# A change to a kernel

A Trainium2 kernel in Tile for eight cores. Each change is traced through the code before it is run; then its result is given, and at the end why.

## The inputs

From the reference program:

~~~python
D_MODEL = 1024
BATCH = 1
SEQ = 1024
DEPTH = 1
CHUNK = 64
NORM_EPS = 1e-6
NEG_INF = -1e30
SWA_HEADS = 8
SWA_KV_HEADS = 2
SWA_HEAD_DIM = 64
SWA_WINDOW = 128
SWA_WINDOW_CHUNKS = SWA_WINDOW // CHUNK
DIFF_HEADS = 4
DIFF_HEAD_DIM = 64
DIFF_Q_BLOCK = 128
A_Q = SWA_HEADS * SWA_HEAD_DIM
A_KV = SWA_KV_HEADS * SWA_HEAD_DIM
B_QK = DIFF_HEADS * 2 * DIFF_HEAD_DIM
B_V = DIFF_HEADS * 2 * DIFF_HEAD_DIM
N_BRANCHES = 2
GATE_W = N_BRANCHES * D_MODEL
SPLIT_WIDTHS = (A_Q, A_KV, A_KV, B_QK, B_QK, B_V, GATE_W)
IN_WIDTH = sum(SPLIT_WIDTHS)
PEER_HEADS = 8
PEER_N_KEYS = 128
PEER_EXPERTS = PEER_N_KEYS * PEER_N_KEYS
PEER_QUERY_DIM = 256
PEER_HALF = PEER_QUERY_DIM // 2
PEER_TOPK = 16
PEER_TOKEN_BLOCK = 128
kernel_name = "hybrid_swa_sink_diffattn_peer_block"
_drawn_inputs = setup_float32
def setup_float32(seed: int = 0) -> dict:
    key = jax.random.key(0)
    ks = jax.random.split(key, 18)
    D = D_MODEL
    nrm = lambda k, shape, s: jax.random.normal(k, shape, jnp.float32) * s
    return {
        "x": nrm(ks[0], (BATCH, SEQ, D), 1.0),
        "norm_mix_g": 1.0 + nrm(ks[1], (DEPTH, D), 0.02),
        "w_in": nrm(ks[2], (DEPTH, D, IN_WIDTH), D ** -0.5),
        "gate_bias": nrm(ks[3], (DEPTH, GATE_W), 0.1),
        "sinks": nrm(ks[4], (DEPTH, SWA_HEADS), 0.5),
        "diff_lambda": nrm(ks[5], (DEPTH, 4, DIFF_HEAD_DIM), 0.1),
        "diff_subln_g": 1.0 + nrm(ks[6], (DEPTH, 2 * DIFF_HEAD_DIM), 0.02),
        "w_up_a": nrm(ks[7], (DEPTH, A_Q, D), A_Q ** -0.5),
        "w_up_b": nrm(ks[8], (DEPTH, B_V, D), B_V ** -0.5),
        "w_out": nrm(ks[9], (DEPTH, D, D), D ** -0.5),
        "norm_ffn_g": 1.0 + nrm(ks[10], (DEPTH, D), 0.02),
        "peer_wq": nrm(ks[11], (DEPTH, D, PEER_HEADS * PEER_QUERY_DIM), D ** -0.5),
        "peer_subkeys": nrm(ks[12], (DEPTH, PEER_HEADS, 2, PEER_N_KEYS, PEER_HALF), PEER_HALF ** -0.5),
        "peer_u": nrm(ks[13], (DEPTH, PEER_EXPERTS, D), D ** -0.5),
        "peer_v": nrm(ks[14], (DEPTH, PEER_EXPERTS, D), PEER_HEADS ** -0.5),
        "norm_final_g": 1.0 + nrm(ks[15], (D,), 0.02),
    }
def setup_float32(seed=0):
    import zlib
    import numpy as np
    out = dict(_drawn_inputs(seed))
    spreads = {}
    factors = {'sinks': 6.239, 'diff_subln_g': 3.192, 'norm_final_g': 8.196, 'norm_ffn_g': 3.649}
    for name, (base, spread) in spreads.items():
        noise = np.random.default_rng([zlib.crc32(name.encode()), seed]).standard_normal(out[name].shape)
        drawn = base * np.exp(spread * noise) if base else spread * noise
        out[name] = __import__('jax').numpy.asarray(drawn.astype(out[name].dtype))
    for name, factor in factors.items():
        out[name] = (out[name] * factor).astype(out[name].dtype)
    return out
def setup_inputs():
    return {k: jnp.asarray(v).astype(jnp.bfloat16) for k, v in setup_float32(0).items()}
~~~

## The kernel

This version passes the check below. Parts that the changes do not touch are left out, as marked.

~~~python
# ... lines 1 to 3 stand in the diff
from concourse import mybir
BF = mybir.dt.bfloat16
F32 = mybir.dt.float32
I32 = mybir.dt.int32
ALU = mybir.AluOpType
ACTF = mybir.ActivationFunctionType
AX = mybir.AxisListType
GROUP = [list(range(8))]
EPS = 1e-6
# ... lines 13 to 23 left out
def _core_tables():
    ct = np.zeros((8, 128, 704), np.float32)
    aug = np.zeros((8, 33, 8, 4, 128), np.float32)
    q = np.arange(128)
    for c in range(8):
        s = 2.0 ** -(c + 1)
        k = np.arange(192) - 64
        b = -s * np.abs(q[:, None] - k[None, :])
# ... lines 32 to 48 left out
        aug[c, 2, :, 0, :] = (-d * 128.0 * np.arange(8))[:, None]
# ... lines 50 to 54 left out
    return ct.astype(ml_dtypes.bfloat16), aug.reshape(8, 33, 4096).astype(ml_dtypes.bfloat16)
SEGS = [(0, 0, 16), (1, 16, 8), (2, 24, 5), (3, 29, 4), (4, 33, 3)]
def _shared_tables():
    t = np.zeros((128, 128 + 240), np.float32)
    t[:, :128] = np.eye(128)
    p = np.arange(128)
    t[p, 128 + 112 + p % 16] = 1.0
    code = []
    for r1 in range(16):
        for r2 in range(16):
            if (r1 + 1) * (r2 + 1) <= 16:
                code.append(r1 * 16 + r2)
    assert len(code) == 50
    code = np.tile(np.array(code, np.int32), 8)
    return t.astype(ml_dtypes.bfloat16), np.broadcast_to(code, (128, 400)).copy()
def kernel(tc, ins, outs):
    nc = tc.nc
    ct_np, aug_np = _core_tables()
    sh_np, code_np = _shared_tables()
    ct_d = nc.inline_tensor(ct_np, name="core_tab")
# ... lines 75 to 80 stand in the diff
        tc.sbuf_pool(name="one", bufs=1) as one,
        tc.psum_pool(name="ps", bufs=8) as psp,
    ):
        def ps(name="ps"):
            return psp.tile([128, 512], F32, name=name, tag="ps")
        def psb(name="psb"):
            return psp.tile([128, 1024], BF, name=name, tag="ps")
        def send(cc, sem, out, in_, **kw):
            cc.remote_dma_broadcast_einops(out, in_, remote_sem=sem, **kw)
            cc.wait_inc(sem, 16, acquire=[out])
        def rsqrt(out, ss, scale, n, tag, p0=0, p1=128):
            v = one.tile([128, n], F32, name=tag + "_v")[p0:p1]
# ... lines 93 to 111 stand in the diff
            oR = fr.tile([128, 8, 192], BF, name="oR")
# ... lines 113 to 124 stand in the diff
                uv = ins["peer_u"][0].rearrange("(c p) d -> p c d", p=128)
                urs = {}
# ... lines 127 to 134 stand in the diff
                D.dma_start(out=ct[:], in_=ct_d[bass.ds(pid, 1), :, :].rearrange("a p n -> (a p) n"))
                sinkb = fr.tile([128, 1], BF, name="sinkb")
                D.dma_start(out=sinkb[:], in_=ins["sinks"][0:1, 0:1].to_broadcast([128, 1]))
                lamp = fr.tile([128, 256], BF, name="lamp")
                D.dma_start(out=lamp[:], in_=ins["diff_lambda"].rearrange("a b c -> a (b c)").to_broadcast([128, 256]))
                gsub = fr.tile([128, 1], BF, name="gsub")
                D.dma_start(out=gsub[:], in_=ins["diff_subln_g"].rearrange("a p -> p a"))
                gbias = fr.tile([128, 16], BF, name="gbias")
                D.dma_start(out=gbias[:], in_=ins["gate_bias"][0].rearrange("(c p) -> p c", p=128))
                wg = fr.tile([128, 8, 2048], BF, name="wg")
                wab = fr.tile([128, 8, 1024], BF, name="wab")
                wua, wub = wab[:, 0:4], wab[:, 4:8]
                wav = ins["w_up_a"][0].rearrange("(k p) n -> p k n", p=128)
                wbv = ins["w_up_b"][0].rearrange("(k p) n -> p k n", p=128)
                wov = ins["w_out"][0].rearrange("(k p) n -> p k n", p=128)
                later = []
                for i in range(8):
                    later.append(lambda i=i: D.dma_start(out=wg[:, :, 256 * i:256 * i + 256], in_=wq3[:, :, 2304 + 256 * i:2560 + 256 * i]))
                for k in range(2):
                    later.append(lambda k=k: D.dma_start(out=wua[:, 2 * k:2 * k + 2], in_=wav[:, 2 * k:2 * k + 2]))
# ... lines 155 to 176 stand in the diff
                        T.transpose(pt[:, k * 128:(k + 1) * 128], urs[i][:, k * 128:(k + 1) * 128], ident)
                    S.copy(uT[:, 0:4, i, :], pt[:, 0:512].rearrange("p (a b) -> p a b", a=4))
                    V.tensor_copy(out=uT[:, 4:8, i, :], in_=pt[:, 512:1024].rearrange("p (a b) -> p a b", a=4))
                    if later:
                        later.pop(0)()
                    if i + 4 < 16:
                        load_u(i + 4)
# ... lines 184 to 188 left out
                V.tensor_tensor(out=lprod[:], in0=lv[:, :, 0], in1=lv[:, :, 1], op=ALU.mult)
                lsum = fr.tile([128, 2], F32, name="lsum")
                V.tensor_reduce(out=lsum[:], in_=lprod[:], axis=AX.X, op=ALU.add)
                lexp = fr.tile([128, 2], F32, name="lexp")
                S.activation(lexp[:], lsum[:], ACTF.Exp)
                nlam = fr.tile([128, 1], F32, name="nlam")
                V.tensor_tensor(out=nlam[:], in0=lexp[:, 1:2], in1=lexp[:, 0:1], op=ALU.subtract)
                V.tensor_scalar(out=nlam[:], in0=nlam[:], scalar1=-0.2, scalar2=None, op0=ALU.add)
                gsub8 = fr.tile([128, 1], F32, name="gsub8")
                V.tensor_scalar(out=gsub8[:], in0=gsub[:], scalar1=0.8, scalar2=None, op0=ALU.mult)
                gbf = fr.tile([128, 16], F32, name="gbf")
# ... lines 200 to 207 stand in the diff
                        T.matmul(p[:], lhsT=wh[:, k, c0:c0 + 128], rhs=XN[:, k // 4, 4 * th:4 * th + 4, k % 4, :], start=(k == 0), stop=(k == 7))
                    pv = p[:].rearrange("p (a c) -> p a c", a=4)
                    S.activation(Tq[0:64, 4 * th:4 * th + 4, sq, :], pv[0:64], ACTF.Copy, scale=0.125)
                    V.tensor_copy(out=Tq[0:64, 4 * th:4 * th + 4, sk, :], in_=pv[64:128])
                def projv(r2):
                    p = ps()
                    for a in range(2):
                        for k in range(8):
                            T.matmul(p[:, a * 192:(a + 1) * 192], lhsT=XN[:, k // 4, 2 * r2 + a, k % 4, :], rhs=wh[:, k, 256:448], start=(k == 0), stop=(k == 7))
                    pv = p[:, 0:384].rearrange("p (a b) -> p a b", a=2)
                    V.tensor_copy(out=Vr[:, 2 * r2:2 * r2 + 2, 0:64], in_=pv[:, :, 0:64])
                    S.copy(Vr[:, 2 * r2:2 * r2 + 2, 65:193], pv[:, :, 64:192])
# ... lines 220 to 225 left out
                wo = fr.tile([128, 8, 1024], BF, name="wo", tag="XN")
                for k in range(4):
                    D.dma_start(out=wo[:, 2 * k:2 * k + 2], in_=wov[:, 2 * k:2 * k + 2])
                D.dma_start(out=wpq[:], in_=ins["peer_wq"][0].rearrange("(k p) n -> p k n", p=128))
                osrc = fr.tile([128, 8, 192], BF, name="osrc")
# ... lines 231 to 241 left out
                def swa_max(ii):
# ... lines 243 to 256 left out
                    sl = slice(2 * ii, 2 * ii + 2)
# ... lines 258 to 287 left out
                def diff_av(i):
# ... lines 289 to 294 left out
                    V.tensor_scalar(out=osrc[:, i, 64:192], in0=po[:, 0:128], scalar1=rc[:], scalar2=None, op0=ALU.mult)
                pws = {}
                def swa_exp(ii):
                    p = ps()
                    for h in range(2):
                        i = 2 * ii + h
                        o = h * 256
                        if i > 0:
                            T.matmul(p[:, o:o + 128], lhsT=Tq[0:97, i - 1, 3, :], rhs=Tq[0:97, i, 2, :], start=True, stop=False)
                            T.matmul(p[:, o:o + 128], lhsT=ident, rhs=ct[:, 320:448], start=False, stop=True)
                        T.matmul(p[:, o + 128:o + 256], lhsT=Tq[0:97, i, 3, :], rhs=Tq[0:97, i, 2, :], start=True, stop=False)
                        T.matmul(p[:, o + 128:o + 256], lhsT=ident, rhs=ct[:, 192:320], start=False, stop=True)
                    pw = pws[ii] = fr2.tile([128, 4, 128], BF, name="pw")
                    o = 1 if ii == 0 else 0
                    S.activation(pw[:, o:4].rearrange("p a b -> p (a b)"), p[:, o * 128:512], ACTF.Exp)
                def swa_av(ii):
                    pw = pws[ii]
                    po = ps()
                    for h in range(2):
                        i = 2 * ii + h
                        o = h * 65
                        if i > 0:
                            T.matmul(po[:, o:o + 65], lhsT=pw[:, 2 * h, :], rhs=Vr[:, i - 1, 0:65], start=True, stop=False)
                        T.matmul(po[:, o:o + 65], lhsT=pw[:, 2 * h + 1, :], rhs=Vr[:, i, 0:65], start=(i == 0), stop=True)
                    pov = po[:, 0:130].rearrange("p (a b) -> p a b", a=2)
                    den = fr2.tile([128, 2], F32, name="den")
# ... lines 321 to 362 stand in the diff
                V.tensor_tensor(out=osq[:], in0=od[:], in1=od[:], op=ALU.mult)
                V.tensor_reduce(out=ssd[:], in_=osq[:], axis=AX.X, op=ALU.add)
                rd = fr.tile([128, 4], F32, name="rd")
                rsqrt(rd[:], ssd[:], 1.0 / 128, 4, "nd")
                odn = fr.tile([128, 4, 128], BF, name="odn")
                V.tensor_tensor(out=odn[:], in0=od[:], in1=rd[:].unsqueeze(2).to_broadcast([128, 4, 128]), op=ALU.mult)
                oaT = fr.tile([128, 4, 128], BF, name="oaT")
                obT = fr.tile([128, 4, 128], BF, name="obT")
                pt = psb()
                for b in range(4):
                    T.transpose(pt[:, b * 128:(b + 1) * 128], oac[:, 2 * b:2 * b + 2, :].rearrange("p a b -> p (a b)"), ident)
                S.copy(oaT[:].rearrange("p a b -> p (a b)"), pt[:, 0:512])
                mT = fr.tile([128, 8, 128], BF, name="mT")
                def up(w, o, hf):
                    pp = ps()
                    for b in range(4):
                        c0 = (hf * 4 + b) * 128
                        for k in range(4):
                            T.matmul(pp[:, b * 128:(b + 1) * 128], lhsT=w[:, k, c0:c0 + 128], rhs=o[:, k, :], start=(k == 0), stop=(k == 3))
                    return pp
                pas = [up(wua, oaT, hf) for hf in range(2)]
                tas = []
                pt2 = psb()
                for b in range(4):
                    T.transpose(pt2[:, b * 128:(b + 1) * 128], odn[:, b, :], ident)
                V.tensor_scalar(out=obT[:].rearrange("p a b -> p (a b)"), in0=pt2[:, 0:512], scalar1=gsub8[:], scalar2=None, op0=ALU.mult)
                for hf in range(2):
                    ta = fr2.tile([128, 512], BF, name="ta")
                    V.scalar_tensor_tensor(out=ta[:], in0=gT[:, hf * 4:hf * 4 + 4, :].rearrange("p a b -> p (a b)"), scalar=1.0, in1=pas[hf][:], op0=ALU.add, op1=ALU.mult)
                    tas.append(ta)
                for hf in range(2):
                    pb2 = up(wub, obT, hf)
                    tb = fr2.tile([128, 512], BF, name="tb")
                    V.scalar_tensor_tensor(out=tb[:], in0=gT[:, 8 + hf * 4:12 + hf * 4, :].rearrange("p a b -> p (a b)"), scalar=1.0, in1=pb2[:], op0=ALU.add, op1=ALU.mult)
                    V.tensor_tensor(out=mT[:, hf * 4:hf * 4 + 4, :].rearrange("p a b -> p (a b)"), in0=tas[hf][:], in1=tb[:], op=ALU.add)
                ss2 = fr.tile([128, 2], F32, name="ss2")
                for hf in range(2):
                    p = ps()
                    for k in range(8):
                        T.matmul(p[:], lhsT=mT[:, k, :], rhs=wo[:, k, hf * 512:(hf + 1) * 512], start=(k == 0), stop=(k == 7))
                    V.scalar_tensor_tensor(out=x2[:, hf * 512:(hf + 1) * 512], in0=p[:], scalar=0.5, in1=xt[:, hf * 512:(hf + 1) * 512], op0=ALU.mult, op1=ALU.add)
                    S.activation(junk[:, hf * 512:(hf + 1) * 512], x2[:, hf * 512:(hf + 1) * 512], ACTF.Square, accum_out=ss2[:, hf:hf + 1])
# ... lines 405 to 411 stand in the diff
                    V.scalar_tensor_tensor(out=xn2[:, sl], in0=x2[:, sl], scalar=r2[:], in1=gffn[:, sl], op0=ALU.mult, op1=ALU.mult)
                for h in range(2):
                    pt = psb()
                    for k in range(4):
# ... lines 416 to 430 stand in the diff
            tc.sbuf_pool(name="bk3", bufs=3, reuse_waits="tile") as bk3,
        ):
            rR = bk.tile([128, 8, 3, 16], BF, name="rR")
            gds = [bk.tile([128, 8, 256], BF, name=f"gd{j}") for j in range(8)]
            H = bk.tile([128, 16, 1024], BF, name="H")
            iox = bk.tile([128, 128, 8], BF, name="iox")
# ... lines 437 to 448 stand in the diff
                for k in range(8):
# ... lines 450 to 525 stand in the diff
                pt = psb()
                for a in range(3):
# ... lines 528 to 542 stand in the diff
                                T.matmul(p[:, t * 128:(t + 1) * 128], lhsT=o2[:, :, 4 * q + t], rhs=o1[:, :, 4 * q + t], start=True, stop=True)
                            t0 = 8 * hf + 4 * q
                            ov = gs[:, :, :, t0:t0 + 4].rearrange("p s i t -> p t s i")
                            iv = p[:].rearrange("p (t s i) -> p t s i", t=4, s=8)
                            S.copy(ov, iv)
# ... lines 548 to 565 stand in the diff
                    tj = slice(16 * j, 16 * j + 16)
                    g4 = gds[j][:].rearrange("p r (i t) -> p i r t", i=16)
                    A[j] = bk3.tile([128, 16, 8, 16], BF, name="A", tag="ga")
                    V.tensor_tensor(out=A[j][:], in0=H[:].rearrange("p i (r t) -> p i r t", r=8)[:, :, :, tj], in1=g4, op=ALU.mult)
                def expert_out(j):
                    py = [ps(), ps()]
                    for i in range(16):
                        for hf in range(2):
                            T.matmul(py[hf][:], lhsT=A[j][:, i].rearrange("p r t -> p (r t)"), rhs=vt[:, i, 512 * hf:512 * hf + 512], start=(i == 0), stop=(i == 15))
                    ys = bk2.tile([128, 1024], BF, name="ys")
                    S.copy(ys[:, 0:512], py[0][:])
                    V.tensor_copy(out=ys[:, 512:1024], in_=py[1][:])
                    send(cc, cc.sems[j], yrt(j), ys[:], rearrange="R (S p) f -> S (R p) f")
# ... lines 579 to 599 stand in the diff
                        mask(j + 1)
                    expert_out(j)
# ... lines 602 to 604 stand in the diff
~~~

## The check

Each version is built for the chip and then run in the instruction-level simulator with its race detector on. The run must end, and the outputs must be finite and agree with the reference within bounds. A version can fail by a data race, a semaphore race, a deadlock, NaN or inf, wrong values, a read of memory that it has not written, or a refusal by the build. The simulator fills memory that was never written with NaN and refuses most reads of bytes that still belong to an earlier tile. Tile gives a tile its slot at its first write; tiles of one tag take their slots in the order in which the code first writes them, while other ready work may be reordered; a deadlock over slots is found when the kernel is built. The race detector takes semaphore waits and drains, with what follows from them, as order. Queue order serves between TensorE's matmuls and transposes, except in the row-tile case below; on another engine it does not order a compute instruction's write after an earlier compute instruction's read, whatever the distance. It also counts as data races, when nothing orders them, two engines on one PSUM bank and 32-partition quadrant, reads included; two matmuls from different row tiles of one tiling mode into one bank and quadrant; and two Pool instructions in which different Q7 cores both read or both write the same 16 partitions, the cores being counted from each operand's start partition. A wait on an engine's compute instruction covers its earlier compute instructions. Most reads of SBUF or PSUM bytes last written under another tensor's name are refused, padding included.

## Change 1, to the kernel above

~~~diff
--- before.py
+++ after.py
@@ -1,3 +1,4 @@
+import contextlib
 import numpy as np
 import ml_dtypes
 import concourse.bass as bass
@@ -75,6 +76,8 @@
     aug_d = nc.inline_tensor(aug_np, name="aug_tab")
     sh_d = nc.inline_tensor(sh_np, name="shared_tab")
     code_d = nc.inline_tensor(code_np, name="code_tab")
+    p32 = np.arange(128) % 32
+    msum_d = nc.inline_tensor((p32[:, None] == p32[None, :]).astype(np.float32), name="msum_tab")
     V, S, P, T, D = nc.vector, nc.scalar, nc.gpsimd, nc.tensor, nc.sync
     with (
         tc.manual_schedule(),
@@ -93,19 +96,24 @@
             t = one.tile([128, n], F32, name=tag + "_t")[p0:p1]
             V.tensor_scalar(out=v, in0=ss, scalar1=scale, scalar2=EPS, op0=ALU.mult, op1=ALU.add)
             V.tensor_scalar(out=out.bitcast(I32), in0=v.bitcast(I32), scalar1=-0.5, scalar2=1597463007.0, op0=ALU.mult, op1=ALU.add)
-            for _ in range(3):
-                V.tensor_tensor(out=t, in0=out, in1=out, op=ALU.mult)
-                V.tensor_tensor(out=t, in0=t, in1=v, op=ALU.mult)
+            for _ in range(2):
+                if n == 1:
+                    V.scalar_tensor_tensor(out=t, in0=out, scalar=v, in1=out, op0=ALU.mult, op1=ALU.mult)
+                else:
+                    V.tensor_tensor(out=t, in0=out, in1=out, op=ALU.mult)
+                    V.tensor_tensor(out=t, in0=t, in1=v, op=ALU.mult)
                 V.tensor_scalar(out=t, in0=t, scalar1=-0.5, scalar2=1.5, op0=ALU.mult, op1=ALU.add)
                 V.tensor_tensor(out=out, in0=out, in1=t, op=ALU.mult)
+        def warm(n, src):
+            pt = psb()
+            for i in range(n):
+                T.transpose(pt[:, 128 * (i % 8):128 * (i % 8) + 128], src, ident)
         sh = one.tile([128, 368], BF, name="sh")
         ident = sh[:, 0:128]
         uT = one.tile([128, 8, 16, 128], BF, name="uT", tag="uT")
-        wpq = one.tile([128, 8, 256], BF, name="wpq")
-        skr = one.tile([128, 2, 128], BF, name="skr")
-        skT = one.tile([128, 2, 128], BF, name="skT")
-        x2 = one.tile([128, 1024], F32, name="x2")
-        ssx = one.tile([128, 1], F32, name="ssx")
+        wp = one.tile([128, 8, 256], BF, name="wp")
+        x2q = [one.tile([128, 256], F32, name=f"x2q{q}") for q in range(4)]
+        msum = one.tile([128, 128], F32, name="msum")
         XT = [one.tile([128, 8, 4, 128], BF, name=f"XT{h}", tag=f"XT{h}") for h in range(2)]
         with tc.sbuf_pool(name="fr", bufs=1) as fr, tc.sbuf_pool(name="fr2", bufs=2) as fr2, tc.sbuf_pool(name="fr4", bufs=4) as fr4:
             XN = fr.tile([128, 2, 8, 4, 128], BF, name="XN", tag="XN")
@@ -113,12 +121,12 @@
             with tc.collective(replica_groups=GROUP, shared_outs=[XN[:], oR[:], XT[0][:], XT[1][:]], sems=5) as cc:
                 xt = fr.tile([128, 1024], BF, name="xt")
                 D.dma_start(out=xt[:], in_=ins["x"][0])
-                gmix = fr.tile([128, 1024], BF, name="gmix")
+                gmix = fr.tile([128, 1024], BF, name="gmix", tag="gmix")
                 D.dma_start(out=gmix[:], in_=ins["norm_mix_g"][0:1, :].to_broadcast([128, 1024]))
                 D.dma_start(out=sh[:], in_=sh_d[:, :])
                 pid = nc.sync.partition_id()
                 wq3 = ins["w_in"][0].rearrange("(k p) n -> p k n", p=128)
-                wh = fr.tile([128, 8, 448], BF, name="wh")
+                wh = fr.tile([128, 8, 448], BF, name="wh", tag="wh")
                 for (o, base, n, f) in ((0, 768, 64, 1), (64, 1280, 64, 1), (128, 0, 64, 1), (192, 512, 64, 4), (256, 640, 64, 4), (320, 1792, 128, 2)):
                     r = pid if f == 1 else pid // f
                     D.dma_start(out=wh[:, :, o:o + n], in_=wq3[:, :, base:base + n * 8 // f][:, :, bass.ds(r * n, n)])
@@ -127,8 +135,34 @@
                 def load_u(i):
                     urs[i] = fr4.tile([128, 1024], BF, name="ur")
                     D.dma_start(out=urs[i][:], in_=uv[:, i, :])
+                def hold(ap):
+                    V.memset(ap, 0.0)
+                wpq = fr.tile([128, 8, 256], BF, name="wpq")
+                skr = fr.tile([128, 2, 128], BF, name="skr")
+                x2 = fr.tile([128, 1024], F32, name="x2")
+                ssx = fr.tile([128, 1], F32, name="ssx")
+                junk = fr.tile([128, 1024], BF, name="junk")
+                ss1 = fr.tile([128, 1], F32, name="ss1")
+                S.activation(junk[:], xt[:], ACTF.Square, accum_out=ss1[:])
+                r1 = fr.tile([128, 1], F32, name="r1")
+                rsqrt(r1[:], ss1[:], 1.0 / 1024, 1, "n1")
+                xn = fr.tile([128, 1024], BF, name="xn", tag="xn")
+                xnT = fr.tile([128, 8, 128], BF, name="xnT")
+                for h in range(2):
+                    sl = slice(512 * h, 512 * h + 512)
+                    V.scalar_tensor_tensor(out=xn[:, sl], in0=xt[:, sl], scalar=r1[:], in1=gmix[:, sl], op0=ALU.mult, op1=ALU.mult)
+                for h in range(2):
+                    pt = psb()
+                    for k in range(4):
+                        T.transpose(pt[:, k * 128:(k + 1) * 128], xn[:, (4 * h + k) * 128:(4 * h + k + 1) * 128], ident)
+                    (S.copy if h == 0 else V.tensor_copy)(xnT[:, 4 * h:4 * h + 4].rearrange("p a b -> p (a b)"), pt[:, 0:512])
+                    send(cc, cc.sems[h], XN[:, h].rearrange("p r a b -> p r (a b)"), xnT[:, 4 * h:4 * h + 4].rearrange("p a b -> p (a b)"), repeat="R p f -> S p R f")
                 for i in range(4):
-                    load_u(i)
+                    urs[i] = fr4.tile([128, 1024], BF, name="ur")
+                hold(urs[0][:, 0:1])
+                for i in range(4):
+                    D.dma_start(out=urs[i][:], in_=uv[:, i, :])
+                warm(48, xn[:, 0:128])
                 Tq = fr.tile([128, 8, 4, 128], BF, name="Tq")
                 D.dma_start(out=Tq[64:97].rearrange("p a b c -> p (a b c)"), in_=aug_d[bass.ds(pid, 1), :, :].rearrange("a p n -> (a p) n"))
                 ct = fr.tile([128, 704], BF, name="ct")
@@ -155,22 +189,9 @@
                 for k in range(2):
                     later.append(lambda k=k: D.dma_start(out=wub[:, 2 * k:2 * k + 2], in_=wbv[:, 2 * k:2 * k + 2]))
                 gffn = fr.tile([128, 1024], BF, name="gffn")
+                later.append(lambda: D.dma_start(out=msum[:], in_=msum_d[:, :]))
                 later.append(lambda: D.dma_start(out=skr[:], in_=ins["peer_subkeys"][0, 0].rearrange("p n d -> n p d")))
                 later.append(lambda: D.dma_start(out=gffn[:], in_=ins["norm_ffn_g"][0:1, :].to_broadcast([128, 1024])))
-                junk = fr.tile([128, 1024], BF, name="junk")
-                ss1 = fr.tile([128, 1], F32, name="ss1")
-                S.activation(junk[:], xt[:], ACTF.Square, accum_out=ss1[:])
-                r1 = fr.tile([128, 1], F32, name="r1")
-                rsqrt(r1[:], ss1[:], 1.0 / 1024, 1, "n1")
-                xn = fr.tile([128, 1024], BF, name="xn")
-                xnT = fr.tile([128, 8, 128], BF, name="xnT")
-                V.scalar_tensor_tensor(out=xn[:], in0=xt[:], scalar=r1[:], in1=gmix[:], op0=ALU.mult, op1=ALU.mult)
-                for h in range(2):
-                    pt = psb()
-                    for k in range(4):
-                        T.transpose(pt[:, k * 128:(k + 1) * 128], xn[:, (4 * h + k) * 128:(4 * h + k + 1) * 128], ident)
-                    (V.tensor_copy if h == 0 else S.copy)(xnT[:, 4 * h:4 * h + 4].rearrange("p a b -> p (a b)"), pt[:, 0:512])
-                    send(cc, cc.sems[h], XN[:, h].rearrange("p r a b -> p r (a b)"), xnT[:, 4 * h:4 * h + 4].rearrange("p a b -> p (a b)"), repeat="R p f -> S p R f")
                 def trans_u(i):
                     pt = psb()
                     for k in range(8):
@@ -200,8 +221,6 @@
                 V.tensor_scalar(out=gbf[:], in0=gbias[:], scalar1=0.5, scalar2=None, op0=ALU.mult)
                 sinkf = fr.tile([128, 1], F32, name="sinkf")
                 V.tensor_copy(out=sinkf[:], in_=sinkb[:])
-                for i in range(4):
-                    trans_u(i)
                 def proj(th, c0, sq, sk):
                     p = ps()
                     for k in range(8):
@@ -321,42 +340,53 @@
                     V.tensor_tensor(out=den[:].unsqueeze(2), in0=pov[:, :, 64:65], in1=sexp[:, 2 * ii:2 * ii + 2].unsqueeze(2), op=ALU.add)
                     V.reciprocal(den[:], den[:])
                     V.tensor_tensor(out=osrc[:, 2 * ii:2 * ii + 2, 0:64], in0=pov[:, :, 0:64], in1=den[:].unsqueeze(2).to_broadcast([128, 2, 64]), op=ALU.mult)
+                gT = fr.tile([128, 16, 128], F32, name="gT")
+                def gate(c4):
+                    p = ps()
+                    for k in range(8):
+                        T.matmul(p[:, 0:128], lhsT=wg[:, k, c4 * 128:(c4 + 1) * 128], rhs=xnT[:, k, :], start=(k == 0), stop=(k == 7))
+                    S.activation(gT[:, c4, :], p[:, 0:128], ACTF.Tanh, bias=gbf[:, c4:c4 + 1], scale=0.5)
                 items = []
                 for ii in range(4):
                     items.append((lambda ii=ii: swa_max(ii), lambda ii=ii: put_negmax([(nms[:, 2 * ii + h:2 * ii + h + 1], 2 * ii + h) for h in range(2)], 2), lambda ii=ii: swa_exp(ii), lambda ii=ii: swa_av(ii)))
                 for i in range(8):
                     items.append((lambda i=i: diff_max(i), lambda i=i: put_negmax([(nmd[:, i:i + 1], i)], 0), lambda i=i: diff_exp(i), lambda i=i: diff_av(i)))
                 n = len(items)
-                nu = 4
-                for t in range(n + 4):
+                nu = 0
+                for t in range(n + 3):
                     if t < n:
                         items[t][0]()
+                    if nu < 14:
+                        trans_u(nu)
+                        nu += 1
                     if 0 <= t - 1 < n:
                         items[t - 1][1]()
+                    if t >= 3:
+                        gate(t - 3)
                     if 0 <= t - 2 < n:
                         items[t - 2][2]()
                     if 0 <= t - 3 < n:
                         items[t - 3][3]()
-                    if t % 2 == 1 and nu < 12 and t > 2:
-                        trans_u(nu)
-                        nu += 1
+                send(cc, cc.sems[2], oR[:], osrc[:], rearrange="R p S f -> S p R f")
+                for c4 in range(n, 16):
+                    gate(c4)
                 while later:
                     later.pop(0)()
-                send(cc, cc.sems[2], oR[:], osrc[:], rearrange="R p S f -> S p R f")
-                gT = fr.tile([128, 16, 128], F32, name="gT")
-                for q4 in range(4):
-                    p = ps()
-                    for b in range(4):
-                        c4 = q4 * 4 + b
-                        for k in range(8):
-                            T.matmul(p[:, b * 128:(b + 1) * 128], lhsT=wg[:, k, c4 * 128:(c4 + 1) * 128], rhs=xnT[:, k, :], start=(k == 0), stop=(k == 7))
-                    for b in range(4):
-                        c4 = q4 * 4 + b
-                        S.activation(gT[:, c4, :], p[:, b * 128:(b + 1) * 128], ACTF.Tanh, bias=gbf[:, c4:c4 + 1], scale=0.5)
+                skT = fr.tile([128, 2, 128], BF, name="skT")
+                pt = psb()
+                for b in range(2):
+                    T.transpose(pt[:, b * 128:(b + 1) * 128], skr[:, b, :], ident)
+                V.tensor_copy(out=skT[:].rearrange("p a b -> p (a b)"), in_=pt[:, 0:256])
+                wqT = fr.tile([128, 2, 1024], BF, name="wqT", tag="wh")
+                for b in range(2):
+                    pt = psb()
+                    for k in range(8):
+                        T.transpose(pt[:, k * 128:(k + 1) * 128], wpq[:, k, b * 128:(b + 1) * 128], ident)
+                    S.copy(wqT[:, b, :], pt[:])
                 om = oR[:].rearrange("p (h m) f -> p h m f", m=2)
                 oac = fr.tile([128, 8, 64], BF, name="oac")
                 S.copy(oac[:], oR[:, :, 0:64])
-                od = fr.tile([128, 4, 128], F32, name="od")
+                od = fr.tile([128, 4, 128], F32, name="od", tag="gmix")
                 V.scalar_tensor_tensor(out=od[:], in0=om[:, :, 1, 64:192], scalar=nlam[:], in1=om[:, :, 0, 64:192], op0=ALU.mult, op1=ALU.add)
                 osq = fr.tile([128, 4, 128], F32, name="osq")
                 ssd = fr.tile([128, 4], F32, name="ssd")
@@ -405,7 +435,7 @@
                 V.tensor_tensor(out=ssx[:], in0=ss2[:, 0:1], in1=ss2[:, 1:2], op=ALU.add)
                 r2 = fr.tile([128, 1], F32, name="r2")
                 rsqrt(r2[:], ssx[:], 1.0 / 1024, 1, "n2")
-                xn2 = fr.tile([128, 1024], BF, name="xn2")
+                xn2 = fr.tile([128, 1024], BF, name="xn2", tag="xn")
                 x2T = fr.tile([128, 8, 128], BF, name="x2T")
                 for h in range(2):
                     sl = slice(512 * h, 512 * h + 512)
@@ -416,15 +446,23 @@
                         T.transpose(pt[:, k * 128:(k + 1) * 128], xn2[:, (4 * h + k) * 128:(4 * h + k + 1) * 128], ident)
                     (V.tensor_copy if h == 1 else S.copy)(x2T[:, 4 * h:4 * h + 4].rearrange("p a b -> p (a b)"), pt[:, 0:512])
                     send(cc, cc.sems[3 + h], XT[h][:].rearrange("p r a b -> p r (a b)"), x2T[:, 4 * h:4 * h + 4].rearrange("p a b -> p (a b)"), repeat="R p f -> S p R f")
+                for k2 in range(4):
+                    p = ps()
+                    for a in range(2):
+                        for b in range(2):
+                            k = 2 * k2 + a
+                            T.matmul(p[:, a * 256 + b * 128:a * 256 + b * 128 + 128], lhsT=wqT[:, b, k * 128:(k + 1) * 128], rhs=skT[:, b, :], start=True, stop=True)
+                    V.tensor_copy(out=wp[:, 2 * k2:2 * k2 + 2, :].rearrange("p a b -> p (a b)"), in_=p[:])
                 while nu < 16:
                     trans_u(nu)
                     nu += 1
-                pt = psb()
-                for b in range(2):
-                    T.transpose(pt[:, b * 128:(b + 1) * 128], skr[:, b, :], ident)
-                V.tensor_copy(out=skT[:].rearrange("p a b -> p (a b)"), in_=pt[:, 0:256])
+                for q in range(4):
+                    for c in range(4):
+                        S.copy(x2q[q][32 * c:32 * c + 32, :], x2[32 * q:32 * q + 32, 256 * c:256 * c + 256])
+                warm(16, xn2[:, 0:128])
         def xk(k, r0, r1):
             return XT[k // 4][:, r0:r1, k % 4, :]
+        rtx = contextlib.ExitStack()
         with (
             tc.sbuf_pool(name="bk", bufs=1, reuse_waits="tile") as bk,
             tc.sbuf_pool(name="bk2", bufs=2, reuse_waits="tile") as bk2,
@@ -437,12 +475,14 @@
             codei = bk.tile([128, 400], I32, name="codei")
             keyi = bk.tile([128, 512], I32, name="keyi")
             ior = bk.tile([128, 16, 16], BF, name="ior")
-            gfin = bk.tile([128, 1024], BF, name="gfin")
+            gfin = bk.tile([128, 256], BF, name="gfin")
+            rt = rtx.enter_context(tc.sbuf_pool(name="rt", bufs=1, reuse_waits="tile"))
             P.iota(keyi[:], pattern=[[0, 4], [1, 128]], base=0, channel_multiplier=0)
             P.iota(ior[:], pattern=[[1, 16], [0, 16]], base=0, channel_multiplier=0, allow_small_or_imprecise_dtypes=True)
             P.iota(iox[:], pattern=[[1, 128], [0, 8]], base=0, channel_multiplier=0, allow_small_or_imprecise_dtypes=True)
             D.dma_start(out=codei[:], in_=code_d[:, :])
-            D.dma_start(out=gfin[:], in_=ins["norm_final_g"].rearrange("(a n) -> a n", a=1).to_broadcast([128, 1024]))
+            for c in range(4):
+                D.dma_start(out=gfin[32 * c:32 * c + 32, :], in_=ins["norm_final_g"].rearrange("(a n) -> a n", a=1)[:, 256 * c:256 * c + 256].to_broadcast([32, 256]))
             def hidden(n):
                 i, th = n // 2, n % 2
                 p = ps()
@@ -450,76 +490,79 @@
                     T.matmul(p[:], lhsT=uT[:, k, i, :], rhs=xk(k, 4 * th, 4 * th + 4), start=(k == 0), stop=(k == 7))
                 S.activation(H[:, i, 512 * th:512 * th + 512], p[:], ACTF.Gelu)
             with tc.collective(replica_groups=GROUP, shared_outs=[rR[:]] + [g[:] for g in gds], sems=9) as cc:
-                qT = bk.tile([128, 2, 1024], BF, name="qT", tag="qm")
-                pq = [ps() for _ in range(4)]
-                for k in range(8):
-                    for b in range(2):
-                        for th in range(2):
-                            T.matmul(pq[b * 2 + th][:], lhsT=wpq[:, k, b * 128:(b + 1) * 128], rhs=xk(k, 4 * th, 4 * th + 4), start=(k == 0), stop=(k == 7))
-                for th in range(2):
-                    S.copy(qT[:, 0, 512 * th:512 * th + 512], pq[th][:])
-                    V.tensor_copy(out=qT[:, 1, 512 * th:512 * th + 512], in_=pq[2 + th][:])
-                sE = bk.tile([128, 8, 2, 128], F32, name="sE", tag="vt")
-                hidden(0)
+                sE = rt.tile([128, 8, 2, 128], F32, name="sE")
+                VT = rt.tile([128, 8, 2, 16], F32, name="VT")
                 for t2 in range(4):
                     p = ps()
                     for a in range(2):
-                        for b in range(2):
-                            o = (a * 2 + b) * 128
-                            T.matmul(p[:, o:o + 128], lhsT=qT[:, b, (2 * t2 + a) * 128:(2 * t2 + a + 1) * 128], rhs=skT[:, b, :], start=True, stop=True)
+                        for k in range(8):
+                            T.matmul(p[:, a * 256:a * 256 + 256], lhsT=XT[k // 4][:, 2 * t2 + a, k % 4, :], rhs=wp[:, k, :], start=(k == 0), stop=(k == 7))
                     V.scalar_tensor_tensor(out=sE[:, 2 * t2:2 * t2 + 2].rearrange("p a b c -> p (a b c)").bitcast(I32), in0=p[:].bitcast(I32), scalar=-128, in1=keyi[:], op0=ALU.bitwise_and, op1=ALU.bitwise_or)
-                VT = bk.tile([128, 8, 2, 16], F32, name="VT")
-                for t in range(8):
-                    for b in range(2):
+                    tb = [(t, b) for t in (2 * t2, 2 * t2 + 1) for b in range(2)]
+                    for t, b in tb:
                         V.max(out=VT[:, t, b, 0:8], in_=sE[:, t, b, :])
+                    for t, b in tb:
                         V.match_replace(out=sE[:, t, b, :], in_to_replace=VT[:, t, b, 0:8], in_values=sE[:, t, b, :], imm_value=-3.0e38)
+                    for t, b in tb:
                         V.max(out=VT[:, t, b, 8:16], in_=sE[:, t, b, :])
-                cand = bk.tile([128, 8, 50], F32, name="cand")
+                ki = rt.tile([128, 8, 2, 16], I32, name="ki")
+                V.tensor_scalar(out=ki[:].rearrange("p a b c -> p (a b c)"), in0=VT[:].rearrange("p a b c -> p (a b c)").bitcast(I32), scalar1=127, scalar2=None, op0=ALU.bitwise_and)
+                kbx = [rt.tile([128, 8, 16, 16], BF, name=f"kbx{c}") for c in range(2)]
+                for n in range(4):
+                    hidden(n)
+                for c in range(2):
+                    S.copy(kbx[c][:], ki[:, :, c, :].unsqueeze(3).to_broadcast([128, 8, 16, 16]))
+                cand = rt.tile([128, 8, 50], F32, name="cand")
                 for (ra, o, n) in SEGS:
                     V.tensor_tensor(out=cand[:, :, o:o + n], in0=VT[:, :, 1, 0:n], in1=VT[:, :, 0, ra:ra + 1].to_broadcast([128, 8, n]), op=ALU.add)
                 V.tensor_tensor(out=cand[:, :, 36:42].rearrange("p a (b c) -> p a b c", b=3), in0=VT[:, :, 1, 0:2].unsqueeze(2).to_broadcast([128, 8, 3, 2]), in1=VT[:, :, 0, 5:8].unsqueeze(3).to_broadcast([128, 8, 3, 2]), op=ALU.add)
                 V.tensor_tensor(out=cand[:, :, 42:50], in0=VT[:, :, 0, 8:16], in1=VT[:, :, 1, 0:1].to_broadcast([128, 8, 8]), op=ALU.add)
                 cf = cand[:].rearrange("p a b -> p (a b)").bitcast(I32)
                 V.scalar_tensor_tensor(out=cf, in0=cf, scalar=-256, in1=codei[:], op0=ALU.bitwise_and, op1=ALU.bitwise_or)
-                best = bk.tile([128, 8, 16], F32, name="best")
-                for t in range(8):
-                    V.max(out=best[:, t, 0:8], in_=cand[:, t, :])
-                    V.match_replace(out=cand[:, t, :], in_to_replace=best[:, t, 0:8], in_values=cand[:, t, :], imm_value=-3.0e38)
-                    V.max(out=best[:, t, 8:16], in_=cand[:, t, :])
+                best = rt.tile([128, 8, 16], F32, name="best")
+                for t4 in range(2):
+                    ts = range(4 * t4, 4 * t4 + 4)
+                    for t in ts:
+                        V.max(out=best[:, t, 0:8], in_=cand[:, t, :])
+                    for t in ts:
+                        V.match_replace(out=cand[:, t, :], in_to_replace=best[:, t, 0:8], in_values=cand[:, t, :], imm_value=-3.0e38)
+                    for t in ts:
+                        V.max(out=best[:, t, 8:16], in_=cand[:, t, :])
                 rsrc = bk.tile([128, 8, 3, 16], BF, name="rsrc")
-                bs = bk.tile([128, 8, 16], F32, name="bs")
+                bs = rt.tile([128, 8, 16], F32, name="bs")
                 V.tensor_tensor(out=bs[:], in0=best[:], in1=best[:, :, 0:1].to_broadcast([128, 8, 16]), op=ALU.subtract)
-                be = bk.tile([128, 8, 16], F32, name="be")
-                for n in range(1, 17):
+                be = rt.tile([128, 8, 16], F32, name="be")
+                for n in range(4, 8):
                     hidden(n)
                 S.activation(be[:], bs[:], ACTF.Exp)
-                ri = bk.tile([128, 2, 128], I32, name="ri")
+                ri = rt.tile([128, 2, 128], I32, name="ri")
                 bi = best[:].rearrange("p a b -> p (a b)").bitcast(I32)
                 V.tensor_scalar(out=ri[:, 0], in0=bi, scalar1=255, scalar2=4, op0=ALU.bitwise_and, op1=ALU.logical_shift_right)
                 V.tensor_scalar(out=ri[:, 1], in0=bi, scalar1=15, scalar2=None, op0=ALU.bitwise_and)
-                rb = bk.tile([128, 2, 8, 16], BF, name="rb")
+                rb = rt.tile([128, 2, 8, 16], BF, name="rb")
                 V.tensor_copy(out=rb[:].rearrange("p a b c -> p (a b c)"), in_=ri[:].rearrange("p a b -> p (a b)"))
-                ki = bk.tile([128, 8, 2, 16], I32, name="ki")
-                V.tensor_scalar(out=ki[:].rearrange("p a b c -> p (a b c)"), in0=VT[:].rearrange("p a b c -> p (a b c)").bitcast(I32), scalar1=127, scalar2=None, op0=ALU.bitwise_and)
-                kb = bk.tile([128, 8, 2, 16], BF, name="kb")
-                V.tensor_copy(out=kb[:].rearrange("p a b c -> p (a b c)"), in_=ki[:].rearrange("p a b c -> p (a b c)"))
-                for c2 in range(2):
-                    mk = bk.tile([128, 8, 16, 16], BF, name="mk", tag="qm")
-                    V.tensor_tensor(out=mk[:], in0=rb[:, c2].unsqueeze(2).to_broadcast([128, 8, 16, 16]), in1=ior[:].unsqueeze(1).to_broadcast([128, 8, 16, 16]), op=ALU.is_equal)
-                    V.tensor_tensor(out=mk[:], in0=mk[:], in1=kb[:, :, c2, :].unsqueeze(3).to_broadcast([128, 8, 16, 16]), op=ALU.mult)
-                    for w in (8, 4, 2):
-                        V.tensor_tensor(out=mk[:, :, 0:w, :], in0=mk[:, :, 0:w, :], in1=mk[:, :, w:2 * w, :], op=ALU.add)
-                    V.tensor_tensor(out=rsrc[:, :, c2, :], in0=mk[:, :, 0, :], in1=mk[:, :, 1, :], op=ALU.add)
-                bsum = bk.tile([128, 8], F32, name="bsum")
+                mk = [rt.tile([128, 8, 16, 16], BF, name=f"mk{c}") for c in range(2)]
+                for c in range(2):
+                    V.tensor_tensor(out=mk[c][:], in0=rb[:, c].unsqueeze(2).to_broadcast([128, 8, 16, 16]), in1=ior[:].unsqueeze(1).to_broadcast([128, 8, 16, 16]), op=ALU.is_equal)
+                for c in range(2):
+                    V.tensor_tensor(out=mk[c][:], in0=mk[c][:], in1=kbx[c][:], op=ALU.mult)
+                for w in (8, 4, 2):
+                    for c in range(2):
+                        V.tensor_tensor(out=mk[c][:, :, 0:w, :], in0=mk[c][:, :, 0:w, :], in1=mk[c][:, :, w:2 * w, :], op=ALU.add)
+                for c in range(2):
+                    V.tensor_tensor(out=rsrc[:, :, c, :], in0=mk[c][:, :, 0, :], in1=mk[c][:, :, 1, :], op=ALU.add)
+                bsum = rt.tile([128, 8], F32, name="bsum")
                 V.tensor_reduce(out=bsum[:], in_=be[:], axis=AX.X, op=ALU.add)
                 V.reciprocal(bsum[:], bsum[:])
                 V.tensor_tensor(out=rsrc[:, :, 2, :], in0=be[:], in1=bsum[:].unsqueeze(2).to_broadcast([128, 8, 16]), op=ALU.mult)
                 send(cc, cc.sems[0], rR[:].rearrange("p r a b -> p r (a b)"), rsrc[:].rearrange("p r a b -> p r (a b)"), rearrange="R p S f -> S p R f")
-                vt = bk.tile([128, 16, 1024], BF, name="vt", tag="vt")
+                rtx.close()
+                vp = rtx.enter_context(tc.sbuf_pool(name="vp", bufs=1, reuse_waits="tile"))
+                vt = vp.tile([128, 16, 1024], BF, name="vt")
                 vv = ins["peer_v"][0].rearrange("(c p) d -> p c d", p=128)
                 for i in range(16):
                     D.dma_start(out=vt[:, i, :], in_=vv[:, i, :])
-                for n in range(17, 22):
+                for n in range(8, 16):
                     hidden(n)
                 rc3 = bk.tile([128, 3, 8, 16], BF, name="rc3")
                 V.tensor_copy(out=rc3[:], in_=rR[:].rearrange("p r a b -> p a r b"))
@@ -528,15 +571,27 @@
                     T.transpose(pt[:, a * 128:(a + 1) * 128], rc3[:, a].rearrange("p r b -> p (r b)"), ident)
                 iT = bk.tile([128, 3, 128], BF, name="iT")
                 V.tensor_copy(out=iT[:].rearrange("p a b -> p (a b)"), in_=pt[:, 0:384])
+                hi = bk.tile([128, 128], I32, name="hi")
+                V.tensor_copy(out=hi[:], in_=iT[:, 0])
+                V.tensor_scalar(out=hi[:], in0=hi[:], scalar1=4, scalar2=None, op0=ALU.logical_shift_right)
+                hl = bk.tile([128, 2, 128], BF, name="hl")
+                V.tensor_copy(out=hl[:, 0], in_=hi[:])
+                V.scalar_tensor_tensor(out=hl[:, 1], in0=hl[:, 0], scalar=-16.0, in1=iT[:, 0], op0=ALU.mult, op1=ALU.add)
                 def gating(j):
                     gs = bk3.tile([128, 8, 16, 16], BF, name="gs", tag="ga")
+                    tg = slice(16 * j, 16 * j + 16)
+                    oa = bk2.tile([128, 8, 16], BF, name="oa")
+                    ob = bk2.tile([128, 16, 16], BF, name="ob")
+                    V.tensor_tensor(out=oa[:], in0=ior[:, 0:8], in1=hl[:, 0, tg].unsqueeze(1).to_broadcast([128, 8, 16]), op=ALU.is_equal)
+                    V.tensor_tensor(out=ob[:], in0=ior[:], in1=hl[:, 1, tg].unsqueeze(1).to_broadcast([128, 16, 16]), op=ALU.is_equal)
+                    V.tensor_tensor(out=oa[:], in0=oa[:], in1=iT[:, 2, tg].unsqueeze(1).to_broadcast([128, 8, 16]), op=ALU.mult)
                     for hf in range(2):
                         o1 = bk2.tile([128, 128, 8], BF, name="o1")
                         o2 = bk2.tile([128, 128, 8], BF, name="o2")
                         tj = slice(16 * j + 8 * hf, 16 * j + 8 * hf + 8)
-                        V.tensor_tensor(out=o1[:], in0=iox[:], in1=iT[:, 0, tj].unsqueeze(1).to_broadcast([128, 128, 8]), op=ALU.is_equal)
-                        V.tensor_tensor(out=o1[:], in0=o1[:], in1=iT[:, 2, tj].unsqueeze(1).to_broadcast([128, 128, 8]), op=ALU.mult)
+                        th = slice(8 * hf, 8 * hf + 8)
                         V.tensor_tensor(out=o2[:], in0=iox[:], in1=iT[:, 1, tj].unsqueeze(1).to_broadcast([128, 128, 8]), op=ALU.is_equal)
+                        V.tensor_tensor(out=o1[:].rearrange("p (a b) t -> p a b t", a=8), in0=oa[:, :, th].unsqueeze(2).to_broadcast([128, 8, 16, 8]), in1=ob[:, :, th].unsqueeze(1).to_broadcast([128, 8, 16, 8]), op=ALU.mult)
                         for q in range(2):
                             p = ps()
                             for t in range(4):
@@ -548,18 +603,14 @@
                     send(cc, cc.sems[1 + j], gds[j][:], gs[:].rearrange("p s i t -> p s (i t)"), rearrange="R p S f -> S p R f")
                 for j in range(8):
                     gating(j)
-                    if j < 5:
-                        hidden(22 + 2 * j)
-                        hidden(23 + 2 * j)
+                    hidden(16 + 2 * j)
+                    hidden(17 + 2 * j)
             yr = [one.tile([128, 4, 1024], BF, name=f"yr{h}", tag=f"XT{h}") for h in range(2)]
-            oall = one.tile([128, 8, 1024], BF, name="oall", tag="uT")
-            of = bk.tile([128, 1024], BF, name="of")
-            jq = bk.tile([128, 1024], BF, name="jq", tag="qm")
-            ss3 = bk.tile([128, 2], F32, name="ss3")
-            r3 = bk.tile([128, 1], F32, name="r3")
-            outv = outs[0][0].rearrange("(r p) d -> p r d", p=128)
+            oall = one.tile([128, 4, 8, 256], BF, name="oall", tag="uT")
+            jq = bk.tile([128, 256], BF, name="jq")
+            outv = outs[0][0].rearrange("(r q t) (c f) -> q c t r f", r=8, q=4, c=4)
             yrt = lambda j: yr[j // 4][:, j % 4, :]
-            with tc.collective(replica_groups=GROUP, shared_outs=[yrt(j) for j in range(8)] + [oall[32 * q:32 * q + 32] for q in range(4)], sems=12) as cc:
+            with tc.collective(replica_groups=GROUP, shared_outs=[yrt(j) for j in range(8)] + [oall[:, q] for q in range(4)], sems=12) as cc:
                 acc = {}
                 A = {}
                 def mask(j):
@@ -579,21 +630,23 @@
                 def gather_y(j):
                     q = j // 2
                     if j % 2 == 0:
-                        acc[q] = [ps(), ps()]
-                    for hf in range(2):
-                        T.matmul(acc[q][hf][:], lhsT=sh[:, 240 - 16 * j:368 - 16 * j], rhs=yrt(j)[:, 512 * hf:512 * hf + 512], start=(j % 2 == 0), stop=(j % 2 == 1))
+                        acc[q] = ps()
+                    for c in range(4):
+                        m0 = 32 * c + 16 * (j % 2)
+                        T.matmul(acc[q][:, 0:256], lhsT=sh[:, 240 - m0:368 - m0], rhs=yrt(j)[:, 256 * c:256 * c + 256], start=(j % 2 == 0 and c == 0), stop=(j % 2 == 1 and c == 3))
                     if j % 2 == 0:
                         return
-                    a, b = 32 * q, 32 * q + 32
-                    for hf in range(2):
-                        sl = slice(512 * hf, 512 * hf + 512)
-                        V.tensor_tensor(out=x2[a:b, sl], in0=acc[q][hf][a:b, :], in1=x2[a:b, sl], op=ALU.add)
-                        S.activation(jq[a:b, sl], x2[a:b, sl], ACTF.Square, accum_out=ss3[a:b, hf:hf + 1])
-                    V.tensor_tensor(out=ssx[a:b], in0=ss3[a:b, 0:1], in1=ss3[a:b, 1:2], op=ALU.add)
-                    rsqrt(r3[a:b], ssx[a:b], 1.0 / 1024, 1, f"n3{q}", a, b)
-                    V.scalar_tensor_tensor(out=of[a:b], in0=x2[a:b], scalar=r3[a:b], in1=gfin[a:b], op0=ALU.mult, op1=ALU.mult)
-                    send(cc, cc.sems[8 + q], oall[a:b], of[a:b], repeat="R p f -> S p R f")
-                    D.dma_start(out=outv[a:b], in_=oall[a:b])
+                    ssq = bk2.tile([128, 1], F32, name="ssq")
+                    V.tensor_tensor(out=x2q[q][:], in0=acc[q][:, 0:256], in1=x2q[q][:], op=ALU.add)
+                    S.activation(jq[:], x2q[q][:], ACTF.Square, accum_out=ssq[:])
+                    T.matmul(acc[q][:, 256:257], lhsT=msum[:], rhs=ssq[:], start=True, stop=True)
+                    r3 = bk2.tile([128, 1], F32, name="r3")
+                    rsqrt(r3[:], acc[q][:, 256:257], 1.0 / 1024, 1, "n3")
+                    of = bk2.tile([128, 256], BF, name="of")
+                    V.scalar_tensor_tensor(out=of[:], in0=x2q[q][:], scalar=r3[:], in1=gfin[:], op0=ALU.mult, op1=ALU.mult)
+                    send(cc, cc.sems[8 + q], oall[:, q], of[:], repeat="R p f -> S p R f")
+                    for c in range(4):
+                        D.dma_start(out=outv[q, c], in_=oall[32 * c:32 * c + 32, q])
                 mask(0)
                 for j in range(8):
                     if j < 7:
@@ -602,3 +655,4 @@
                     if j > 0:
                         gather_y(j - 1)
                 gather_y(7)
+            rtx.close()
~~~

### Trace

1. The diff, in order.
- `msum_d`: a new float32 [128,128] inline table, loaded into `msum` through `later`.
- `rsqrt`: two Newton steps instead of three; for `n == 1`, `scalar_tensor_tensor` with pointer scalar `v`.
- `warm`: n transposes into one PSUM tile that nothing reads.
- Pool "one": `wp`, `x2q`, `msum` join; `wpq`, `skr`, `x2`, `ssx` move to `fr`, `skT` to `fr` later.
- Tags `gmix`, `wh`, `xn` become shared with `od`, `wqT`, `xn2`.
- The norm and its sends move ahead; `hold` memsets `urs[0][:, 0:1]` before the loads.
- The pipeline loop: `trans_u` from t=0, `gate(t - 3)`, n+3 trips.
- `wqT`, `skT`, `wp`: query weights times subkeys, folded.
- `x2q`: 32-row quarters moved to 32-partition column blocks.
- `rt`/`vp` pools through an ExitStack; routing and `hidden` reordered.
- `gating`: one-hot from high and low parts.
- Output: one PSUM bank per q, partition-sum matmul, new `oall`, `outv`.

2. `rsqrt` accuracy. The bit-trick seed has about 3.4% error. Step one gives 1.5·e² ≈ 1.8e-3, step two ≈ 5e-6. That is far below bf16. The integer arithmetic is fp32, as before. At `n == 1` all of `v`, `out`, `t` are [128,1] float32, and `scalar=v` is a [P,1] operand. In `n3`, `ss` is `acc[q][:, 256:257]`, one PSUM input to VectorE, which is legal. `_v` and `_t` in "one" share tag "n3" by name with one slot; the four calls reuse it, and Tile orders them.

3. `warm(48, xn[:, 0:128])`: 48 transposes into eight column ranges of one bank. Does a tile with writes and no reader hang a slot? A release depends on all accessors, the transposes included, so it comes free. `ident` was loaded from `sh_d`; `xn` was written. TensorE rewriting its own bank has queue order.

4. `hold(urs[0][:, 0:1])` writes the first tile's slot after the norm, then the loads write. The memset and the DMA are WAW in one tile and Tile orders them. `urs[0..3]` are four slots of `fr4`. `load_u(i + 4)` follows the transposes of `urs[i]`. The tag is the keyword name "ur" in both places. The order of first writes is 0,1,2,3, then 4 from `trans_u(0)`.

5. Shared tags. `gmix` is last read by the `xn` STT early; `od`, float32 [128,4,128] = 2048 bytes, equals 1024 bf16. `wh` is [8·448·2] = 7168 bytes and `wqT` 4096; `wh` is last read by the projections, all before. `xn` is read by transposes and `warm`; `xn2` comes later. Does any later read of the old tile exist? `gate` reads `xnT`, not `xn`; `warm(16, xn2...)` reads the new name. Nothing prints a stale read.

6. The `later` list: 8 `wg` entries, 2 `wua`, 2 `wub`, `msum`, `skr`, `gffn`, 15 in all. `trans_u` pops one per call. At trip t the call precedes `gate(t - 3)`. Trip t=3 has done trans_u(0..3), so `later` 0..3 are issued: `wg` blocks 0..3, columns 0..1023. `gate(0)` reads columns 0..127, block 0. At t=14, `gate(11)` reads columns 1408..1535, block 5. Trips 0..13 issue 14 entries, so `wg` is complete by trip 7. After the send, gates 12..15 read blocks 6 and 7. All are written ahead. The left-out lines might pop too, which only makes it earlier. Are 14 items popped by trip 13, leaving `gffn`, then drained by `while later`? Yes; `skr` is entry 13, issued. The remaining trans_u 14 and 15 find `later` empty.

7. Deadlock over `fr2`/`ur` slots: the loop adds `gate` with one PSUM slot each. Stages per trip allocate at most eight banks; each is evacuated by work that depends only on earlier things. In `swa_max` and the rest, PSUM tiles live inside a stage. `gate` evacuates through S, which stands in program order before the following S work. With `manual_schedule` the engine order is that of the code. At `gate`, T waits for the `wg` DMA, `xnT` and its PSUM slot; D is the queue for the `wg` DMA, and `load_u` on D waits for `urs` transposes earlier on T. In `trans_u(i)`, the pop comes before `load_u(i+4)`, and D's wait is for transposes already issued. No cycle.

8. Send of `oR`: before, `later` drained on D ahead of the send; now the send is first. `cc` is the collective and its waits are on the sem. Each of sems 0..4 is used once in this block. The reads of `oR` follow `acquire=[out]`.

9. The fold. Scores are q·sk with q = x·Wq, so wp[d, b·128+n] = Σ_h wq[d, b·128+h]·sk[b,n,h]. `wqT[:, b, k*128..]` is the transpose of `wpq[:, k, b-block]`: partition h, free d within chunk k. lhsT = that [h, d], rhs = `skT[:, b, :]` [h, n]. The output is partition d, column n, at a·256+b·128 of 512, copied to `wp[:, 2*k2:2*k2+2]`. Four `start=True` groups write disjoint columns and none accumulates later, so a cleared bit loses nothing. Rounding `wp` to bf16 replaces rounding q to bf16; similar size. Is the per-head selection of `wpq` (`peer_wq[0]` viewed as 256 columns) as before? It is unchanged.

10. The scoring in t2: for a=0, 8 accumulating matmuls into columns 0..255, then a=1 start into 256..511. Group 0 is finished before `first_mm` of group 1, so clearing its bits is harmless. lhsT `XT[...][:, 2*t2+a, k%4, :]` is [d, 128 tokens].

11. `x2q`: `S.copy(x2q[q][32c:32c+32], x2[32q:32q+32, 256c:...])` moves partitions between 32-aligned starts, on ScalarE with input and output start partitions different. The passing `V.tensor_copy(out=Tq[0:64...], in_=pv[64:128])` uses such a shift on VectorE; the lanes address by start. 32 partitions from any quadrant start is allowed. `x2` is in `fr`, read here before it closes.

12. The `gather_y` map. Token t=32q+r. `sh[:, 240 - m0:368 - m0]` with the table one at column 128+112+p%16 = 240+p%16: column index m has a one where m = m0 + p%16. With m0 = 32c+16(j%2), up to 112, the slice is 128..256 for 112 and 240..368 for 0, in bounds. So output row 32c+16(j%2)+p%16 sums over the 8 senders; columns 256c. `start` at j even, c=0, writes all 128 rows (zeros elsewhere), and `stop` at j odd, c=3. Between j even and j odd, `expert_out` uses other banks. The tile is 1 bank, and gather of even and odd lie in one group. Good.

13. `msum` matmul: fp32 lhsT and rhs [128,1], column 256 of the same bank with `start=True` after the group closed; columns 0..255 keep data. V has read them first, since `ssq` follows `x2q`. msum[p,m]=1 where p%32 == m%32, the sum over four c blocks. The result is the full row sum. Both operands are float32, which matches.

14. Slots of PSUM at the end: `acc` takes 1, `expert_out` 2, masks none. Eight suffice.

15. Pools. `rt` opens after `bk3` and inside `bk`; `rtx.close()` before `vp` opens, so stack order holds. Is `rtx` closed before `bk3` exits? `rtx.close()` at 12 spaces stands inside the with. `vt` takes `rt`'s bytes with `reuse_waits="tile"`. `rsrc` and `rR` live in `bk`, while `rc3`, `iT`, `hi`, `hl`, `jq` are allocated in `bk` after `rt` or `vp` opened. If a pool's size were fixed at entry this would not build. The passing code allocates in `one` with `yr` while inner pools are open, so late tiles in an outer pool occur. `rsrc` is allocated in `bk` while `rt` is open in the same way.

16. Space late: `vt` 32 KiB, H 32, gds 32, uT 32, XT 16, A/gs 12, o1/o2 8, wp 4, x2q 4; sum about 191 KiB with `keyi`, `codei`, `iox` and others. `rt`: sE 8, kbx 16, mk 16, cand 1.6 and smaller, about 46 KiB, against `vt` 32. With `rt` open: uT 32, XT 16, wp 4, x2q 4, msum .5, sh .7 ≈ 58; bk: rR .75, gds 32, H 32, iox 2, codei 1.6, keyi 2, ior .5, gfin .5, rsrc .75, rc3 .75, iT .75, hi .5, hl .5, jq .5 ≈ 75; bk2: o1, o2 4 each two-buffered = 8, ys 4, of 1, oa .5, ob 1 ≈ 14; bk3 4·3 = 12. The total 58+75+14+12+46 = 205 KiB stands near 208. The sum needs bytes.

17. Correcting 16: `kbx` and `mk` are 4096 bytes a tile, 8192 a pair, and o1/o2 are 2048 each. `rt` is 8192+1024+1024+8192+8192+1600+1536+1024+512+32 = 31328 bytes, below `vt` at 32768. one ≈ 58848, bk 76864, bk2 14976, bk3 12288. With `vt` the total is 195744 against about 212,800, so it fits. In the front phase the printed tiles reach about 205 KB, but left-out lines hold further tiles, so that total cannot be formed. Net growth is `wp` 4096 + `x2q` 4096 + `msum` 512 + `skT`/`wqT` shared, less `od` 2048 and `xn2` 2048: about 4.6 KB.

18. `gating`: index = 16·hi+lo. `hl[:,0]` ≤ 7 against `ior[:, 0:8]`, `hl[:,1]` = idx − 16·hi ≤ 15, exact in bf16. `o1` viewed (a b) gives a·16+b. The weight multiplies `oa`. Hidden: 0..3, 4..7, 8..15, then 16+2j, 17+2j up to 31; H is complete before `mask`.

19. Output: token = 128r+32q+t, matching `"(r q t) (c f)"`; `oall[32c:32c+32, q]` is [t, r, f]. Sems 8..11 are used once each. `oall` on `uT`'s tag is written after the last `hidden`.

20. Weighing. The riskiest new access is the `msum` matmul into a bank that VectorE has just read: `ssq` depends on `x2q`, which closes it by data, and Tile tracks the rest. The remaining doubt is space in the front phase, whose deciding lines are left out. The forecast is a pass.

Verdict before the run: it passes the check (chance of passing: 75 in 100).

### Result

The version passed the check.

## Why change 1 passed

A near version deadlocked:

~~~text
concourse.bass_interp.DeadlockException: Deadlock detected!
Tile osq_1147 (needed by I-1149, InstTensorTensor from kernel.py::393) is waiting for a slot of tag 'junk' of pool 'fr' (bufs=1); all of that tag's slots are held by junk_144.
If the tiles on a line above must be live at the same time, raise bufs= for their tag or give some of them another tag.
Core 0, ins I-1150, InstTensorReduce from kernel.py::394 deadlocked waiting for instruction I-1149, InstTensorTensor from kernel.py::393 to complete in instruction I-1150
Core 0, ins I-1154, InstTensorScalarPtr from kernel.py::97 deadlocked waiting for instruction I-1150, InstTensorReduce from kernel.py::394 to complete in instruction I-1154
[cut]
~~~

From that version to this one:

~~~diff
--- before.py
+++ after.py
@@ -142,5 +142,5 @@
                 x2 = fr.tile([128, 1024], F32, name="x2")
                 ssx = fr.tile([128, 1], F32, name="ssx")
-                junk = fr.tile([128, 1024], BF, name="junk", tag="junk")
+                junk = fr.tile([128, 1024], BF, name="junk")
                 ss1 = fr.tile([128, 1], F32, name="ss1")
                 S.activation(junk[:], xt[:], ACTF.Square, accum_out=ss1[:])
@@ -389,5 +389,5 @@
                 od = fr.tile([128, 4, 128], F32, name="od", tag="gmix")
                 V.scalar_tensor_tensor(out=od[:], in0=om[:, :, 1, 64:192], scalar=nlam[:], in1=om[:, :, 0, 64:192], op0=ALU.mult, op1=ALU.add)
-                osq = fr.tile([128, 4, 128], F32, name="osq", tag="junk")
+                osq = fr.tile([128, 4, 128], F32, name="osq")
                 ssd = fr.tile([128, 4], F32, name="ssd")
                 V.tensor_tensor(out=osq[:], in0=od[:], in1=od[:], op=ALU.mult)
~~~

The place closest to breaking is the reuse of one-slot tags in pool `fr`. This change gives old slots to later tiles: `od` takes tag "gmix", `wqT` takes "wh", `xn2` takes "xn". Each works because the earlier tile's last access stands before the later tile's first write: `gmix` is last read by the `xn` step, `wh` by the projections, `xn` by `warm(48, xn[:, 0:128])`.

`junk` has a longer life. Its first write is the early `S.activation(junk[:], xt[:], ACTF.Square, accum_out=ss1[:])`, but it is written again after the output projection: `S.activation(junk[:, hf * 512:(hf + 1) * 512], x2[...], ACTF.Square, ...)`. `osq` lies between the two. In this version `junk` and `osq` have no shared tag, so each has its own slot.

The near version put both on tag "junk". Its message names the pair: `osq_1147` waits for a slot "held by junk_144". The slot comes free only after junk's last accessor, which needs `x2`, hence `mT`, `obT`, `odn`, `rd`, `ssd` and so `osq` itself: a cycle. The following lines, the reduce waiting for I-1149 and I-1154 for I-1150, are that chain's start. The rule comes from the message, Tile's release of a slot, which waits for every access to its tile, and the code. Tile finds it at build, so nothing reaches a chip.

The trace in hindsight. The forecast was right, but step 5 checked only `gmix`, `wh` and `xn`; `junk`, written on both sides of `osq`, was never examined.

Step 17's net growth is nearly right: "one" gains 8704 bytes and loses `wpq`, `skr`, `skT`, `x2`, `ssx`, which all move to `fr`, where `od` and `xn2` each give up 2048 by sharing a tag; that makes 8704 − 4096 = 4608, but "one" also loses 192 bytes of `rsqrt` scratch, since the four pairs of tags from `f"n3{q}"` become one pair, so growth is 4416, and the total "4.6 KB" is slightly too high. Its "`skT`/`wqT` shared" holds for `wqT` alone: `skT` keeps a slot of its own in `fr`. False: step 2's claim that `_v` and `_t` share tag "n3" with one slot. The code names them `n3_v` and `n3_t`, so each has its own slot, which the four calls reuse. Step 16's 205 KiB was corrected in 17.

Step 13's "V has read them first" is closed by `ssq`. Step 11 inferred ScalarE's partition shift from a VectorE copy; step 15 inferred late allocation. The pass settles these and the front-phase space, which rested on left-out lines.

To carry over. When tiles are put on one tag with bufs=1, find the last access of the earlier tile, scratch outputs included, and check that it does not depend on the later tile's first write.
